# A change to a kernel

A Trainium2 kernel in raw Bass. Each change is traced through the code before it is run; then its result is given, and at the end why.

## The inputs

From the reference program:

~~~python
D_MODEL = 2048
BATCH = 1
SEQ = 256
DEPTH = 2
MEM_TOKENS = 256
EPS = 1e-6
ROPE_THETA = 10000.0
Q_BLOCK = 128
MLA_HEADS = D_MODEL // 256
QK_NOPE_DIM = 128
QK_ROPE_DIM = 64
QK_HEAD_DIM = QK_NOPE_DIM + QK_ROPE_DIM
V_HEAD_DIM = 128
Q_LORA_RANK = D_MODEL // 4
KV_LORA_RANK = D_MODEL // 8
MLA_WIDTH = MLA_HEADS * V_HEAD_DIM
CONV_WIDTH = D_MODEL // 4
CONV_K = 3
MEM_HEADS = 4
MEM_HEAD_DIM = D_MODEL // 16
MEM_WIDTH = MEM_HEADS * MEM_HEAD_DIM
MIX_WIDTH = MLA_WIDTH + CONV_WIDTH + MEM_WIDTH
IN_SPLITS = (Q_LORA_RANK, KV_LORA_RANK, QK_ROPE_DIM, CONV_WIDTH, CONV_WIDTH, CONV_WIDTH, MEM_WIDTH, MIX_WIDTH)
IN_COLS = Q_LORA_RANK + KV_LORA_RANK + QK_ROPE_DIM + 3 * CONV_WIDTH + MEM_WIDTH + MIX_WIDTH
DEPTH_2 = 1
GRID_W = 64
CTX_LEN = 256
N_MIXERS = 3
N_MOD = 6
MLP_HIDDEN = 4 * D_MODEL
NORM_EPS = 1e-6
FNET_GROUPS = 8
FNET_GROUP_DIM = D_MODEL // FNET_GROUPS
HGRN_EXPAND = 128
HGRN_HEADS = D_MODEL // HGRN_EXPAND
HGRN_DK = HGRN_EXPAND
HGRN_CHUNK = 16
def setup_inputs(seed=0):
    out = dict(first_inputs(seed))
    for name, value in second_inputs(seed + 1).items():
        if name != "x":
            out[name + "_2"] = value
    return out
def setup_inputs(seed=0):
    import zlib
    import numpy as np
    out = dict(_drawn_inputs(seed))
    spreads = {}
    factors = {'q_norm_g': 8.0, 'kv_norm_g': 8.0, 'mem_norm_g': 8.0, 'b_mod_2': 6.4, 'norm_g_2': 4.31}
    for name, (base, spread) in spreads.items():
        noise = np.random.default_rng([zlib.crc32(name.encode()), seed]).standard_normal(out[name].shape)
        drawn = base * np.exp(spread * noise) if base else spread * noise
        out[name] = __import__('jax').numpy.asarray(drawn.astype(out[name].dtype))
    for name, factor in factors.items():
        out[name] = (out[name] * factor).astype(out[name].dtype)
    return out
~~~

## The kernel

This version passes the check below. Parts that the changes do not touch are left out, as marked.

~~~python
from contextlib import ExitStack
import concourse.bass as bass
from concourse import mybir
F32 = mybir.dt.float32
F32R = mybir.dt.float32r
I32 = mybir.dt.int32
BF16 = mybir.dt.bfloat16
ALU = mybir.AluOpType
ACT = mybir.ActivationFunctionType
AX_X = mybir.AxisListType.X
P = 128
D = 2048
SEQ = 256
MT = SEQ // P
KT = D // P
DEPTH = 2
HEADS, NOPE, ROPE, VD = 8, 128, 64, 128
QHEAD = NOPE + ROPE
QL, KVL = 512, 256
QLT, KVT = QL // P, KVL // P
CW = 512
CT = CW // P
# ... lines 23 to 27 left out
C_KV = C_Q + QL
C_GB = C_KV + KVL + ROPE
C_GC = C_GB + CW
C_XIN = C_GC + CW
C_QM = C_XIN + CW
C_GATE = C_QM + MH * P
UNITW = 2048
RAW = 4
# ... lines 36 to 42 stand in the diff
    + [("gate", "FM", 512, 4, 4)] * 4 + [("wo", "TM", 512, 4, 4)] * 4
)
NG = len(GROUPS)
UNIT_AT = [sum(g[3] for g in GROUPS[:i]) for i in range(NG + 1)]
LU = UNIT_AT[-1]
LH = 2 * LU
H_AT = [2 * u for u in UNIT_AT]
G_OF = {name: i for i, name in reversed(list(enumerate(g[0] for g in GROUPS)))}
ENDED = {H_AT[g + 1]: g for g in range(NG)}
MK_END = H_AT[1] - 2
assert LU % RAW == 0 and LH % HIR == 0 and NG % 2 == 1
FN_H = DEPTH * LH
ML_H = FN_H + 32
END_H = ML_H + 4 * 64
def acc_of(g):
    return (g + 1) % 2
def group_of(s):
    return max(g for g in range(NG) if H_AT[g] <= s)
ACT_READS = [g for g in range(NG) if GROUPS[g][0] not in ("xin", "gb")]
DVE_READS = [g for g in range(NG) if GROUPS[g][0] in ("mem", "uq", "xin", "gb", "gate", "wo")]
def act_reads(l, g):
    return l * len(ACT_READS) + sum(r <= g for r in ACT_READS)
def dve_reads(l, g):
    return l * len(DVE_READS) + sum(r <= g for r in DVE_READS)
ACT0, DVE0 = act_reads(DEPTH - 1, NG - 1), dve_reads(DEPTH - 1, NG - 1)
DVE1 = DVE0 + 4
GATE_PART = (2, 0, 1, 3)
# ... lines 70 to 82 stand in the diff
MEM_HEAD = {f: LH - 10 + 2 * f for f in range(4)}
# ... lines 84 to 90 stand in the diff
    for l in range(DEPTH):
        for s in range(18, 139):
            if s not in HEAVY and s % 5:
                yield l * LH + s
    for s in range(1, 30):
        if s % 8:
# ... lines 97 to 109 left out
    for step in mod_slots():
# ... lines 111 to 132 left out
def build_program(nc, x, memt, positions, small, w_in, w_uq, w_ukv, w_mk, w_mv, w_o, post_g,
# ... lines 134 to 136 left out
    with ctx:
        origin = nc.sbuf_base + (-nc.sbuf_base) % 64
        def at(name, shape, kb, dt=F32):
            return nc.alloc_sbuf_tensor_at(name, shape, dt, offset=origin + int(kb * 1024))
        def sem(name):
            return ctx.enter_context(nc.semaphore(name))
        H = at("H", [P, 2, KT, SEQ], 0, F32R)
        Y = at("Y", [P, 2, KT, SEQ], 32, F32R)
        Hhi, Hlo, Yhi, Ylo = H[:, 0], H[:, 1], Y[:, 0], Y[:, 1]
        raw = [at(f"raw{i}", [P, UNITW], 64 + 8 * i) for i in range(RAW)]
# ... lines 147 to 149 left out
        A = 128
        qlh = at("qlh", [P, QLT, SEQ], A, F32R)
        qll = at("qll", [P, QLT, SEQ], A + 4, F32R)
        kvh = at("kvh", [P, KVT, SEQ], A + 8, F32R)
        kvl = at("kvl", [P, KVT, SEQ], A + 10, F32R)
# ... lines 155 to 158 left out
        junk = at("junk", [P, D], A, BF16)
        memr = at("memr", [P, 2, 4, SEQ], A + 4)
        rows = [at(f"rows{i}", [KT, P], A + 10 + i) for i in range(2)]
        O = at("O", [P, KT, SEQ], A + 12)
        xn = at("xn", [P, MT, D], A + 12)
        csx = at("csx", [P, MT, 2 * SEQ], A + 12)
# ... lines 165 to 176 stand in the diff
        sinT = at("sinT", [P, SEQ], A + 59)
        mrow = at("mrow", [P, SEQ], A + 60)
        pos = at("pos", [P, SEQ], A + 54, I32)
        ang = at("ang", [P, 2, SEQ], A + 55)
        mrot = at("mrot", [P, MT, P], A + 45)
        memx = at("memx", [P, KT, SEQ], 48)
# ... lines 183 to 200 left out
        ident = at("ident", [P, P], m)
        ones = at("ones", [P, 8], m + 0.5)
        gs = at("gs", [P, G_CONST], m + 0.5625)
# ... lines 204 to 211 left out
        sc = at("sc", [P, 64], m + 1.96875)
        SS, MS, RS = 0, 4, 8
        LS, LM, LR = 12, 16, 20
        NM, RSUM, RINV = 24, 28, 32
        PS = 36
# ... lines 217 to 219 left out
        banks = ctx.enter_context(nc.psum_tensor("banks", [P, 8, 512], F32))
        flat_banks = banks.rearrange("p b n -> p (b n)")
        acc = [flat_banks[:, 1024 * i:1024 * (i + 1)] for i in range(2)]
        M = [banks[:, 4 + i, :] for i in range(4)]
# ... lines 224 to 227 left out
        raw_in = [sem(f"raw_in{i}") for i in range(RAW)]
        first_in = sem("first_in")
        hi_ready, lo_ready, half_used = sem("hi_ready"), sem("lo_ready"), sem("half_used")
        acc_act, acc_dve = sem("acc_act"), sem("acc_dve")
        ident_in, x_in, small_in, post_in = map(sem, ("ident_in", "x_in", "small_in", "post_in"))
        mem_in = [sem(f"mem_in{i}") for i in range(4)]
        memr_in = [sem(f"memr_in{i}") for i in range(2)]
        vec_in, rope_in, c_in, dft_in = map(sem, ("vec_in", "rope_in", "c_in", "dft_in"))
        ones_set, pow_set = sem("ones_set"), sem("pow_set")
        rope_step, ang_ready, sin_ready, c_exp, cv_step = map(sem, ("rope_step", "ang_ready", "sin_ready", "c_exp", "cv_step"))
        sq_step, pool_step = sem("sq_step"), sem("pool_step")
# ... lines 239 to 247 stand in the diff
        row_sq, o_ss, o_rstd, x_new = map(sem, ("row_sq", "o_ss", "o_rstd", "x_new"))
        mod_in = [sem(f"mod_in{i}") for i in range(MRING)]
        mod_used, mod_T, mod_out = map(sem, ("mod_used", "mod_T", "mod_out"))
        r_ready, r_T, rows_ready, rows_out = map(sem, ("r_ready", "r_T", "rows_ready", "rows_out"))
        row_in = [sem(f"row_in{i}") for i in range(2)]
        csx_ready, ab_ps, ab_out, ab_val, f_ps, f_pq, f_mix, f_hi, f_lo = map(sem, (
            "csx_ready", "ab_ps", "ab_out", "ab_val", "f_ps", "f_pq", "f_mix", "f_hi", "f_lo"))
        x2_T, x2_rot, x2_row, x2_rowed, x2_val, x2_hi, x2_lo = map(sem, (
            "x2_T", "x2_rot", "x2_row", "x2_rowed", "x2_val", "x2_hi", "x2_lo"))
        m_cross, m_pre, m_sq, m_hi, m_lo = map(sem, ("m_cross", "m_pre", "m_sq", "m_hi", "m_lo"))
        fin_step, stored = sem("fin_step"), sem("stored")
        def flat(ap):
            return ap.rearrange("p h n -> p (h n)")
# ... lines 261 to 271 left out
        def split_hi(act, step):
# ... lines 273 to 277 left out
            nc.scalar.activation(whi[step % HIR][:, 0:n], raw[u % RAW][:, (step % 2) * n:(step % 2) * n + n],
                                 ACT.Copy).then_inc(hi_ready, 1)
        def split_lo(dve, step):
# ... lines 281 to 283 left out
            nc.vector.tensor_tensor(wlo[u % RAW][:, part], raw[u % RAW][:, part],
                                    whi[step % HIR][:, 0:n].bitcast(F32), ALU.subtract).then_inc(lo_ready, 1)
        def mm(o, a, b, start, stop):
            return nc.tensor.matmul(o, a, b, start=start, stop=stop, skip_group_check=True)
        def halves(step, width, nk):
            n = nk * width
            hi = whi[step % HIR][:, 0:n].rearrange("p (k n) -> p k n", n=width)
            lo = wlo[step // 2 % RAW][:, (step % 2) * n:(step % 2) * n + n].rearrange("p (k n) -> p k n", n=width)
            return hi, lo
        def fm_half(step, ps, act_in, cols, k0, nk, first, last, width):
            hi, lo = halves(step, width, nk)
            ah, al = act_in
            for kk in range(nk):
                k = k0 + kk
                for t, col in enumerate(cols):
                    o = ps[:, t * SEQ:(t + 1) * SEQ]
                    mm(o, col(hi[:, kk, :]), ah[:, k, :], first and kk == 0 and t % 2 == 0, False)
                    mm(o, col(hi[:, kk, :]), al[:, k, :], False, False)
                    w = mm(o, col(lo[:, kk, :]), ah[:, k, :], False, last and kk == nk - 1)
            return w
        def tm_half(step, ps, act_in, k0, nk, first, last, width):
            hi, lo = halves(step, width, nk)
            ah, al = act_in
# ... lines 307 to 313 stand in the diff
                    w = mm(o, al[:, k, tok], hi[:, kk, :], False, last and kk == nk - 1)
            return w
        def pair_half(step, b0, k0, nk, first, last):
            hi, lo = halves(step, 512, nk)
            for kk in range(nk):
                k = k0 + kk
                for t in range(4):
                    cols = slice(t * P, (t + 1) * P)
                    mm(banks[:, b0 + t, :], hi[:, kk, cols], H[:, :, k, :], first and kk == 0, False)
                    w = mm(banks[:, b0 + t, 0:SEQ], lo[:, kk, cols], Hhi[:, k, :], False, last and kk == nk - 1)
            return w
        def ukv_half(step, ps, k, first, last):
            hi, lo = halves(step, 512, 1)
            fm_half(step, ps, (kvh, kvl), [lambda w: w[:, 0:NOPE], lambda w: w[:, 256:256 + NOPE]], k, 1, first, last, 512)
            def vcols(w):
                return w[:, 0, :].rearrange("p (h c) -> p h c", h=2)[:, :, NOPE:NOPE + VD]
            for t in range(MT):
                o = ps[:, 512 + t * SEQ:512 + (t + 1) * SEQ].rearrange("p (h c) -> p h c", h=2)
                tok = slice(t * P, (t + 1) * P)
                mm(o, kvh[:, k, tok], vcols(hi), first and t == 0, False)
# ... lines 334 to 339 stand in the diff
        def mod(i):
            return modT[:, i * KT:(i + 1) * KT]
        def ng(i):
            return ngs[:, i * KT:(i + 1) * KT]
        block = ctx.enter_context(nc.Block())
# ... lines 345 to 433 left out
        def _(pool):
# ... lines 435 to 439 left out
            def rstd(s0, m0, r0, done, n=2):
# ... lines 441 to 467 left out
        def _(act):
            def square(t, n):
                nc.scalar.activation(junk[:, :], X[:, t, :], ACT.Square, scale=D ** -0.5,
                                     accum_out=sc[:, SS + 2 + t:SS + 3 + t]).then_inc(sq_step, 1)
                act.wait_ge(sq_step, n)
            def row_squares(tiles, n):
                for t in range(MT):
                    q = junk[:, t * 512 + 1024 * (n % 2):(t + 1) * 512 + 1024 * (n % 2)]
                    w = nc.scalar.activation(q, tiles[t], ACT.Square, scale=D ** -0.5,
                                             accum_out=sc[:, PS + 4 * t + n:PS + 4 * t + n + 1])
                    w.then_inc(row_sq, 1)
            def round_mem(l, f):
# ... lines 480 to 485 left out
                nc.scalar.activation(memh[:, f % 8, :], mem_tile(l, f), ACT.Copy,
                                     scale=gs[:, KT + f:KT + f + 1]).then_inc(mem_hi, 1)
            act.dma_start(pos[:, :], positions.partition_broadcast(P)).then_inc(rope_in, 16)
            act.dma_start(gs[:, :], small[0]).then_inc(small_in, 16)
            act.dma_start(ropev[:, :], rope_c).then_inc(rope_in, 16)
            act.dma_start(ident[:, :], consts).then_inc(ident_in, 16)
# ... lines 492 to 502 left out
            def ended(act, l, g):
                name = GROUPS[g][0]
                a = acc[acc_of(g)]
                i = g - G_OF[name]
                act.wait_ge(half_used, l * LH + H_AT[g + 1])
                if name == "mem":
# ... lines 509 to 529 stand in the diff
                if name == "uq":
                    act.wait_ge(rope_out, l * 5 + i + 1)
                    for b in range(4):
                        w = nc.scalar.activation(swap[32 * b:32 * b + 32, :], a[32 * (b ^ 1):32 * (b ^ 1) + 32, 512:768], ACT.Copy)
                    w.then_inc(swap_in, 1)
                    nc.scalar.activation(flat(O[:, 2 * i:2 * i + 2, :]), a[:, 0:512], ACT.Copy).then_inc(acc_act, 1)
                if name == "ukv":
                    nc.scalar.activation(V[:, :, 256 * i:256 * i + 256],
                                         a[:, 512:1024].rearrange("p (t n) -> p t n", t=MT), ACT.Copy)
                    if i == 3:
                        act.wait_ge(rope_out, l * 5 + 5)
                    nc.scalar.activation(flat(kn[:, 2 * i:2 * i + 2, :]), a[:, 0:512], ACT.Copy).then_inc(acc_act, 1)
                if name == "gate":
                    if i:
                        act.wait_ge(y_lo, l * 4 + i)
                    nc.scalar.activation(flat(gate[:, :, :]), a, ACT.Tanh, scale=0.5).then_inc(g_tanh, 1)
                    act.wait_ge(g_tanh, l * 4 + i + 1)
                    act.sem_inc(acc_act, 1)
                if name == "wo":
# ... lines 549 to 554 stand in the diff
                    split_hi(act, base + s + AHEAD)
                    if l and s == 0:
                        ended(act, l - 1, NG - 1)
                    if l == 0 and s == 10:
                        act.wait_ge(ang_ready, 1)
                        nc.scalar.activation(sinT[:, :], ang[:, 0, :], ACT.Sin).then_inc(sin_ready, 1)
                        nc.scalar.activation(cosT[:, :], ang[:, 1, :], ACT.Sin).then_inc(sin_ready, 1)
                    if l == 0 and s == 13:
                        act.wait_ge(c_in, 16)
                        nc.scalar.activation(cv[:, KT:2 * KT], cv[:, 0:KT], ACT.Exp, scale=-1.0).then_inc(c_exp, 1)
# ... lines 565 to 567 left out
                    if l == 0 and s in MSQ_AT:
# ... lines 569 to 571 left out
                        nc.scalar.activation(flat(msq[:, four_tiles, :]), flat(memx[:, four_tiles, :]), ACT.Square).then_inc(mem_sq, 1)
                    if l == 0 and s == MROW_AT + 1:
                        act.wait_ge(mem_T, 1)
                        nc.scalar.activation(mrow[:, :], M[1][:, 0:SEQ], ACT.Copy).then_inc(mem_row, 1)
                    if s == X_SQ_AT[l]:
# ... lines 577 to 582 left out
                        act.sem_inc(x_ss, 1)
                    for h in range(NH):
                        b = h % 2
                        if s == QK_AT[h]:
                            act.wait_ge(nm_ready, l * NH + h + 1)
                            scale = float(QHEAD if h < HEADS else P) ** -0.5
                            for t in range(MT):
                                w = nc.scalar.activation(prob[:, b, t, :], M[b][:, t * SEQ:(t + 1) * SEQ], ACT.Exp, scale=scale,
                                                         bias=sc[:, NM + 2 * b + t:NM + 2 * b + t + 1],
                                                         accum_out=sc[:, RSUM + 2 * b + t:RSUM + 2 * b + t + 1])
                            w.then_inc(exp_ready, 1)
                        if s == QK_AT[h] + PT_LAG:
                            act.wait_ge(PT_done, l * NH + h + 1)
                            nc.scalar.activation(flat(probT[:, :, :]), M[2], ACT.Copy).then_inc(PT_out, 1)
                        if s == QK_AT[h] + PV_LAG:
                            act.wait_ge(PV_done, l * NH + h + 1)
                            nc.scalar.activation(O[:, h if h < HEADS else h + CT, :], M[3][:, 0:SEQ], ACT.Copy).then_inc(o_out, 1)
                    for f in MEM_HEAD:
                        if s == MEM_HEAD[f] and l + 1 < DEPTH:
                            act.wait_ge(small_in, 16 * l + 32)
                            round_mem(l + 1, f)
                    if X_T_AT <= s < X_T_AT + KT // 2:
                        for f in (2 * (s - X_T_AT), 2 * (s - X_T_AT) + 1):
                            act.wait_ge(x_T, l * KT + f + 1)
# ... lines 607 to 616 stand in the diff
                        if s == H_AT[G_OF["gate"] + i + 1] + 2:
                            act.wait_ge(y_val, l * 4 + i + 1)
                            part = GATE_PART[i]
                            nc.scalar.activation(Yhi[:, 4 * part:4 * part + 4, :], gate[:, :, :], ACT.Copy).then_inc(y_hi, 1)
                    for h in range(NH):
                        b = h % 2
                        if s == QK_AT[h] + 1:
                            act.wait_ge(inv_ready, l * NH + h + 1)
                            for t in range(MT):
                                w = nc.scalar.activation(prob[:, b, t, :], prob[:, b, t, :], ACT.Copy,
                                                         scale=sc[:, RINV + 2 * b + t:RINV + 2 * b + t + 1])
# ... lines 628 to 630 left out
            nc.scalar.activation(rows[0][:, :], M[0][0:KT, 0:P], ACT.Copy).then_inc(rows_ready, 1)
# ... lines 632 to 639 left out
            for g in range(KT // 2 + 2):
                if g < KT // 2:
# ... lines 642 to 644 left out
                    nc.scalar.activation(flat(pq[:, g % 2, :, :]), bank(g), ACT.Copy).then_inc(f_pq, 1)
                if g >= 2:
                    act.wait_ge(f_mix, g - 1)
                    nc.scalar.activation(Hhi[:, 2 * g - 4:2 * g - 2, :], mix[:, g % 2, :, :], ACT.Copy).then_inc(f_hi, 1)
            for s in range(33):
                if s < 32:
                    split_hi(act, FN_H + s + AHEAD)
                if s and s % 8 == 0:
# ... lines 653 to 656 left out
                    act.sem_inc(acc_act, 1)
# ... lines 658 to 672 left out
            for q in range(4):
                base = ML_H + 64 * q
# ... lines 675 to 693 left out
        def _(dve):
            def tt(o, a, b, op):
                return nc.vector.tensor_tensor(o, a, b, op)
# ... lines 697 to 725 left out
            def mod_unit(at_step):
# ... lines 727 to 734 left out
                else:
                    dve.wait_ge(mod_used, j)
                    nc.vector.scalar_tensor_tensor(modacc[:, :], modw[j % MRING][:, :], co, modacc[:, :],
                                                   ALU.mult, ALU.add).then_inc(mod_used, 1)
            def mod_added(at_step):
                if at_step - 1 in MOD_SUM:
# ... lines 741 to 743 left out
                    tt(cols, M[3][:, MODCOL:MODCOL + 8], cols, ALU.add).then_inc(mod_out, 1)
# ... lines 745 to 754 left out
            def wo_ended(l, i):
                dve.wait_ge(post_in, 16 * l + 16)
                scaled_rows(acc[acc_of(G_OF["wo"] + i)], post, i, 2 * (4 * l + i)).then_inc(acc_dve, 1)
            def gate_ended(l, i, part_of):
                n = l * 4 + i + 1
                part = GATE_PART[i]
                own = slice(4 * part, 4 * part + 4)
                g = G_OF["gate"] + i
                if part_of == 0:
                    dve.wait_ge(g_tanh, n)
                    nc.vector.scalar_tensor_tensor(flat(gate[:, :, :]), flat(gate[:, :, :]), 1.0, acc[acc_of(g)],
                                                   ALU.add, ALU.mult).then_inc(acc_dve, 1)
                if part_of == 1:
                    dve.wait_ge(acc_dve, dve_reads(l, g))
                    dve.wait_ge(o_out, l * NH + sum(q + PV_LAG <= H_AT[g + 1] for q in QK_AT))
                    nc.vector.scalar_tensor_tensor(flat(gate[:, :, :]), flat(gate[:, :, :]), 0.5, flat(O[:, own, :]),
                                                   ALU.mult, ALU.mult).then_inc(y_val, 1)
                if part_of == 2:
                    dve.wait_ge(y_hi, n)
                    tt(Ylo[:, own, :], gate[:, :, :], Yhi[:, own, :].bitcast(F32), ALU.subtract).then_inc(y_lo, 1)
            def ended(l, g):
                name = GROUPS[g][0]
                a = acc[acc_of(g)]
# ... lines 778 to 796 stand in the diff
                    tt(o, a[:, 512:768], cosT[:, :], ALU.mult).then_inc(acc_dve, 1)
                    tt(swap[:, :], swap[:, :], sinT[:, :], ALU.mult).then_inc(rope_prod, 1)
                    dve.wait_ge(rope_prod, 5 * l + i + 2)
                    tt(o, o, swap[:, :], ALU.add).then_inc(rope_out, 1)
                    dve.wait_ge(rope_out, 5 * l + i + 2)
                if name == "xin":
                    dve.wait_ge(acc_act, act_reads(l, G_OF["gc"]))
                    nc.vector.memset(U[:, :, 0:1], 0.0)
                    nc.vector.memset(U[:, :, SEQ + 1:SEQ + 2], 0.0)
                    tt(U[:, :, 1:SEQ + 1], a.rearrange("p (t n) -> p t n", n=SEQ), O[:, HEADS:HEADS + CT, :],
                       ALU.mult).then_inc(acc_dve, 1)
                    dve.wait_ge(acc_dve, dve_reads(l, g))
                if name == "gb":
                    own = O[:, HEADS:HEADS + CT, :]
                    tt(flat(own), a, flat(own), ALU.mult).then_inc(acc_dve, 1)
# ... lines 812 to 843 stand in the diff
                    split_lo(dve, base + s + AHEAD)
                    mod_added(base + s)
                    if l and s == 0:
                        ended(l - 1, NG - 1)
                        dve.wait_ge(acc_act, act_reads(l - 1, NG - 1))
# ... lines 849 to 852 left out
                    if l == 0 and s == 11:
                        dve.wait_ge(sin_ready, 2)
                        step(nc.vector.tensor_scalar(sinT[:, :], sinT[:, :], ropev[:, 1:2], None, ALU.mult), n_rope + 1)
                        step(tt(cosT[:, :], cosT[:, :], cosT[:, :], ALU.mult), n_rope + 2)
                        step(nc.vector.tensor_scalar(cosT[:, :], cosT[:, :], -2.0, 1.0, ALU.mult, ALU.add), n_rope + 3)
                    if l == 0 and s == 14:
                        dve.wait_ge(c_exp, 1)
                        nc.vector.tensor_scalar(cv[:, KT:2 * KT], cv[:, KT:2 * KT], 1.0, None, ALU.add).then_inc(cv_step, 1)
# ... lines 861 to 863 left out
                        tt(cv[:, 2 * KT:], cv[:, 2 * KT:], cv[:, 0:KT], ALU.mult).then_inc(cv_step, 1)
                        dve.wait_ge(cv_step, 3)
                        dve.wait_ge(vec_in, 32)
                    for h in range(NH):
                        b = h % 2
                        n = l * NH + h + 1
                        if s == QK_AT[h]:
                            dve.wait_ge(S_ready, n)
# ... lines 872 to 876 left out
                        if s == QK_AT[h] + 1:
                            dve.wait_ge(exp_ready, n)
                            nc.vector.reciprocal(sc[:, RINV + 2 * b:RINV + 2 * b + 2], sc[:, RSUM + 2 * b:RSUM + 2 * b + 2]).then_inc(inv_ready, 1)
# ... lines 880 to 885 left out
                    if l == 0 and s in MSQ_AT:
                        i = MSQ_AT.index(s)
                        if i:
# ... lines 889 to 891 left out
                            tt(flat(msq[:, 0:4, :]), flat(msq[:, 0:4, :]), flat(msq[:, 4 * i:4 * i + 4, :]), ALU.add).then_inc(mem_add, 1)
                        if i == 3:
                            for n, half in ((3, 2), (4, 1)):
                                dve.wait_ge(mem_add, n)
                                tt(flat(msq[:, 0:half, :]), flat(msq[:, 0:half, :]), flat(msq[:, half:2 * half, :]), ALU.add).then_inc(mem_add, 1)
                    if l == 0 and s == MSUM_AT:
                        dve.wait_ge(mem_sum, 1)
                        nc.vector.tensor_scalar(sc[:, SS:SS + 2], M[0][:, 0:2], 1.0 / D, None, ALU.mult).then_inc(mem_ss, 1)
# ... lines 900 to 905 left out
                    if s == MK_END:
                        dve.wait_ge(half_used, base + s)
                        dve.wait_ge(mem_row, 1)
                        tt(mkT[:, :, :], acc[0].rearrange("p (t n) -> p t n", n=SEQ),
                           mrow[:, :].unsqueeze(1).broadcast_to([P, MH, SEQ]), ALU.mult).then_inc(acc_dve, 1)
                    for t in range(MT):
                        if s == X_N_AT[l] + t:
                            dve.wait_ge(x_rstd, l + 1)
                            nc.vector.tensor_scalar(xn[:, t, :], X[:, t, :], sc[:, RS + 2 + t:RS + 3 + t], None, ALU.mult).then_inc(x_xn, 1)
                    if X_T_AT <= s < X_T_AT + KT // 2:
                        for f in (2 * (s - X_T_AT), 2 * (s - X_T_AT) + 1):
                            dve.wait_ge(x_hi, l * KT + f + 1)
                            nc.vector.scalar_tensor_tensor(Hlo[:, f, :], M[f % 4][:, 0:SEQ], gs[:, f:f + 1],
# ... lines 919 to 925 stand in the diff
                        if s == H_AT[G_OF["xin"] + 1] + 1 + t:
                            o = O[:, HEADS + t, :]
                            for tap in range(3):
                                wt = gs[:, C_CONV + 3 * t + tap:C_CONV + 3 * t + tap + 1]
                                if tap == 0:
                                    w = nc.vector.tensor_scalar(o, U[:, t, 0:SEQ], wt, None, ALU.mult)
                                else:
                                    w = nc.vector.scalar_tensor_tensor(o, U[:, t, tap:tap + SEQ], wt, o, ALU.mult, ALU.add)
                                w.then_inc(conv_step, 1)
                                dve.wait_ge(conv_step, 12 * l + 3 * t + tap + 1)
# ... lines 936 to 940 left out
            dve.wait_ge(acc_act, ACT0)
            row_sums().then_inc(o_ss, 1)
            dve.wait_ge(mod_out, 6)
            tt(R[:, 0:KT], mod(2), ng(1), ALU.mult).then_inc(r_ready, 1)
# ... lines 945 to 950 left out
            for t in range(MT):
                dve.wait_ge(x_rstd, DEPTH + t + 1)
                nc.vector.tensor_scalar(csx[:, t, :], cs[:, t, :], sc[:, RS + 2 + t:RS + 3 + t], None, ALU.mult).then_inc(csx_ready, 1)
            for g in range(KT // 2):
                dve.wait_ge(ab_out, g + 1)
                tt(AB[:, 2 * g:2 * g + 2, 0], AB[:, 2 * g:2 * g + 2, 0], S1[:, 2 * g:2 * g + 2], ALU.add).then_inc(ab_val, 1)
            for g in range(KT // 2 + 2):
                if g >= 2:
                    dve.wait_ge(f_hi, g - 1)
                    tt(Hlo[:, 2 * g - 4:2 * g - 2, :], mix[:, g % 2, :, :], Hhi[:, 2 * g - 4:2 * g - 2, :].bitcast(F32),
                       ALU.subtract).then_inc(f_lo, 1)
# ... lines 962 to 1018 left out
            for q in range(4):
                base = ML_H + 64 * q
# ... lines 1021 to 1059 left out
            for t in range(MT):
                for c in (slice(0, D // 2), slice(D // 2, D)):
                    nc.vector.scalar_tensor_tensor(X[:, t, c], fin[:, t, c], sc[:, OR + t:OR + t + 1], X[:, t, c],
                                                   ALU.mult, ALU.add).then_inc(x_new, 1)
        @block.tensor
        def _(pe):
            pe.wait_ge(ident_in, 16)
            pe.wait_ge(ones_set, 1)
            def sums_read(at_step):
                n = sum(t < at_step for t in MOD_SUM)
                if n:
                    pe.wait_ge(mod_out, n)
# ... lines 1072 to 1077 left out
            for l in range(DEPTH):
                base = l * LH
                for s in range(LH):
# ... lines 1081 to 1085 left out
                    if l == 0 and s == MROW_AT:
                        pe.wait_ge(mem_rot, 1)
                        for t in range(MT):
                            i = nc.tensor.transpose(M[1][:, t * P:(t + 1) * P], mrot[:, t, :], ident[:, :])
                        i.then_inc(mem_T, 1)
                    if X_T_AT <= s < X_T_AT + KT // 2:
                        if s == X_T_AT:
                            pe.wait_ge(x_xn, 2 * l + 2)
                            pe.wait_ge(mem_row, 1)
                            sums_read(base + s)
                        for f in (2 * (s - X_T_AT), 2 * (s - X_T_AT) + 1):
                            if f >= 4:
                                pe.wait_ge(x_lo, l * KT + f - 3)
                            for t in range(MT):
# ... lines 1100 to 1118 stand in the diff
                            pe.wait_ge(PT_out, n)
                            if h >= 1:
                                pe.wait_ge(o_out, n - 1)
                            sums_read(base + s)
                            mem_head = h - HEADS
                            for kt in range(MT):
                                v = V[:, kt, h * VD:(h + 1) * VD] if h < HEADS else mv[:, kt, mem_head * P:(mem_head + 1) * P]
                                i = mm(M[3][:, 0:SEQ], v, probT[:, kt, :], kt == 0, kt == MT - 1)
                            i.then_inc(PV_done, 1)
                    for h in range(NH):
                        n = l * NH + h + 1
# ... lines 1130 to 1139 left out
                    for h in range(NH):
# ... lines 1141 to 1143 left out
                        if s == QK_AT[h]:
                            if h == 0:
                                pe.wait_ge(acc_act, act_reads(l, G_OF["xin"] - 1))
                                pe.wait_ge(rope_out, l * 5 + 5)
                                pe.wait_ge(lat[1]["lo"], l + 1)
                            if h == HEADS:
                                pe.wait_ge(acc_act, act_reads(l, G_OF["qmem"]))
                            if h >= 2:
                                pe.wait_ge(exp_ready, n - 2)
                            for t in range(MT):
                                tok = slice(t * P, (t + 1) * P)
                                o = M[b][:, t * SEQ:(t + 1) * SEQ]
                                if h < HEADS:
                                    mm(o, O[:, h, tok], kn[:, h, :], True, False)
                                    i = mm(o, qpe[:, h // 2, tok], kpe[:, h % 2, :], False, True)
                                else:
                                    i = mm(o, O[:, h + CT, tok], mkT[:, mem_head, :], True, True)
# ... lines 1161 to 1168 stand in the diff
                        mod_sums(base + s)
                    g = group_of(s)
                    name, kind, width, units, nk = GROUPS[g]
                    first, last = s == H_AT[g], s == H_AT[g + 1] - 1
                    n = nk // 2
                    k0 = (s - H_AT[g]) * n
                    step = base + s
                    if name == "mem":
                        j, v = s // 4, s // 2 % 2
                        if l and s in (0, 2):
                            pe.wait_ge(acc_act, act_reads(l - 1, NG - 2 + v))
                            pe.wait_ge(acc_dve, dve_reads(l - 1, NG - 2 + v))
                        k0 = 4 * j + s % 2 * n
                        pe.wait_ge(mem_lo, l * KT + k0 + n)
# ... lines 1183 to 1191 left out
                    if first and g > 1:
                        of = max(g - 2, 0)
                        if of in ACT_READS:
                            pe.wait_ge(acc_act, act_reads(l, of))
                        if of and of in DVE_READS:
                            pe.wait_ge(acc_dve, dve_reads(l, of))
                    if name == "qlat":
                        pe.wait_ge(x_lo, l * KT + k0 + n)
                    if name == "uq" and first:
                        pe.wait_ge(lat[0]["lo"], l + 1)
                    if name == "ukv" and first:
                        pe.wait_ge(lat[1]["lo"], l + 1)
                    if name == "wo":
                        pe.wait_ge(y_lo, l * 4 + GATE_PART.index(k0 // 4) + 1)
                    pe.wait_ge(lo_ready, step + 1)
                    a = acc[acc_of(g)]
# ... lines 1208 to 1214 stand in the diff
                        w = ukv_half(step, a, k0, first, last)
                    w.then_inc(half_used, 1)
            pe.wait_ge(acc_dve, DVE0 - 1)
            pe.wait_ge(r_ready, 1)
            pe.wait_ge(o_out, DEPTH * NH)
            nc.tensor.transpose(M[0][0:KT, 0:P], R[:, 0:KT], ident[:, :]).then_inc(r_T, 1)
            even, odd = slice(0, P + 1), slice(P + 1, SEQ)
            pe.wait_ge(acc_dve, DVE0)
            pe.wait_ge(rows_ready, 1)
            sums_read(FN_H)
# ... lines 1225 to 1243 left out
            for s in range(32):
# ... lines 1245 to 1249 left out
                if s % 8 == 0:
                    if n < 2:
                        pe.wait_ge(f_pq, 2 * n + 2)
                    else:
                        pe.wait_ge(acc_act, ACT0 + n - 1)
# ... lines 1255 to 1257 left out
                tm_half(step, acc[n % 2], (Hhi, Hlo), 2 * (s % 8), 2, s % 8 == 0, s % 8 == 7, 512).then_inc(half_used, 1)
# ... lines 1259 to 1275 left out
            for q in range(4):
                for s in range(64):
# ... lines 1278 to 1305 left out
                    k0 = 2 * (s % 8)
# ... lines 1307 to 1311 left out
def kernel(**inputs):
# ... lines 1313 to 1322 left out
    half = ROPE // 2
# ... lines 1324 to 1347 left out
~~~

## The check

Each version is built for the chip and then run in the instruction-level simulator with its race detector on. The run must end, and the outputs must be finite and agree with the reference within bounds. A version can fail by a data race, a semaphore race, a deadlock, NaN or inf, wrong values, a read of memory that it has not written, or a refusal by the build. The simulator fills memory that was never written with NaN and refuses most reads of bytes that still belong to an earlier tile.

## Change 1, to the kernel above

~~~diff
--- before.py
+++ after.py
@@ -36,7 +36,7 @@
 HIR = 4
 AHEAD = 3
 GROUPS = (
-    [("mem", "MEM", 512, 8, 4), ("qlat", "FM", 512, 4, 4), ("kvlat", "FM", 384, 4, 4),
+    [("mem", "MEM", 512, 8, 4), ("qlat", "TM", 512, 4, 4), ("kvlat", "TM", KVL + ROPE, 4, 4),
      ("gc", "FM", 512, 4, 4)]
     + [("uq", "UQ", 384, 1, 4)] * 4 + [("ukv", "UKV", 512, 1, 2)] * 4
     + [("xin", "FM", 512, 4, 4), ("gb", "FM", 512, 4, 4), ("qmem", "FM", 512, 4, 4)]
@@ -70,13 +70,13 @@
 QK_AT = [59 + 3 * h for h in range(HEADS)] + [84 + 3 * h for h in range(MH)]
 NH = HEADS + MH
 PT_LAG, PV_LAG = 4, 6
-SUM_LAG, ROT_LAG, ROW_LAG, HI_LAG = 2, 4, 7, 8
+NORM_LAG, T_LAG, HI_LAG, KPE_LAG = 2, 4, 5, 6
 C_CONV = 2 * KT + QLT + KVT
 G_CONST = C_CONV + 3 * CT + 10
 X_SQ_AT = (5, 2)
 X_N_AT = (7, 5)
 X_T_AT = 9
-LAT_AT = (H_AT[G_OF["gc"] - 1], H_AT[G_OF["gc"]] + 1)
+LAT_AT = (H_AT[G_OF["qlat"] + 1], H_AT[G_OF["kvlat"] + 1])
 MSQ_AT = (0, 1, 2, 3)
 MSUM_AT, MROW_AT = 5, 7
 MEM_AT = {f: 4 * (f // 4 - 1) + f % 4 // 2 for f in range(4, KT)}
@@ -84,7 +84,7 @@
 MCH = MODCOLS // 1024
 MRING = 3
 MOD_LEAD = 4
-M3_BUSY = {q + PV_LAG for q in QK_AT} | {LAT_AT[1] + ROW_LAG}
+M3_BUSY = {q + PV_LAG for q in QK_AT}
 HEAVY = ({31, 32, 33} | {40, 41, 42, 44, 46, 48} | set(range(64, 69)) | {72}
          | {e + i for e in (88, 96, 104, 112) for i in range(2)} | {120, 128, 136})
 def mod_slots():
@@ -165,12 +165,12 @@
         otok = at("otok", [P, MT, D], A + 12)
         qpe = at("qpe", [P, HEADS // 2, SEQ], A + 28)
         kn = at("kn", [P, HEADS, SEQ], A + 32)
-        rawlat = at("rawlat", [P, QLT + KVT, SEQ], A + 32)
+        qn = at("qn", [P, MT, QL], A + 32)
+        kvn = at("kvn", [P, MT, KVL + 2 * ROPE], A + 36)
         swap = at("swap", [P, SEQ], A + 38)
-        rot = at("rot", [P, MT, P], A + 39)
         kpe = at("kpe", [P, 2, SEQ], A + 40)
         V = at("V", [P, MT, HEADS * VD], A + 42)
-        sqlat = at("sqlat", [P, QLT + KVT, SEQ], A + 42)
+        sqlat = at("sqlat", [P, MT, QL], A + 42, BF16)
         mkT = at("mkT", [P, MH, SEQ], A + 50)
         mv = at("mv", [P, MT, MH * P], A + 54)
         cosT = at("cosT", [P, SEQ], A + 58)
@@ -239,9 +239,9 @@
         mem_sq, mem_add, mem_sum, mem_ss, mem_rstd, mem_rot, mem_T, mem_row, mem_hi, mem_lo = map(sem, (
             "mem_sq", "mem_add", "mem_sum", "mem_ss", "mem_rstd", "mem_rot", "mem_T", "mem_row", "mem_hi", "mem_lo"))
         x_ss, x_rstd, x_xn, x_T, x_hi, x_lo = map(sem, ("x_ss", "x_rstd", "x_xn", "x_T", "x_hi", "x_lo"))
-        LN = ("raw", "sq", "sum", "ss", "rstd", "rot", "row", "val", "hi", "lo")
+        LN = ("ss", "rstd", "norm", "T", "hi", "lo")
         lat = [{n: sem(f"{w}_{n}") for n in LN} for w in ("q", "kv")]
-        swap_in, rope_prod, rope_out, conv_step = map(sem, ("swap_in", "rope_prod", "rope_out", "conv_step"))
+        kpe_T, swap_in, rope_prod, rope_out, conv_step = map(sem, ("kpe_T", "swap_in", "rope_prod", "rope_out", "conv_step"))
         S_ready, mx_ready, nm_ready, exp_ready, inv_ready, P_ready, PT_done, PT_out, PV_done, o_out = map(sem, (
             "S_ready", "mx_ready", "nm_ready", "exp_ready", "inv_ready", "P_ready", "PT_done", "PT_out", "PV_done", "o_out"))
         g_tanh, y_val, y_hi, y_lo = map(sem, ("g_tanh", "y_val", "y_hi", "y_lo"))
@@ -307,7 +307,7 @@
             for kk in range(nk):
                 k = k0 + kk
                 for t in range(MT):
-                    o = ps[:, t * width:(t + 1) * width]
+                    o = ps[:, t * 512:t * 512 + width]
                     tok = slice(t * P, (t + 1) * P)
                     mm(o, ah[:, k, tok], hi[:, kk, :], first and kk == 0, False)
                     mm(o, ah[:, k, tok], lo[:, kk, :], False, False)
@@ -334,6 +334,8 @@
                 mm(o, kvh[:, k, tok], vcols(lo), False, False)
                 w = mm(o, kvl[:, k, tok], vcols(hi), False, last)
             return w
+        def latent_tile(w, k):
+            return M[2 * w + k // 2][:, k % 2 * SEQ:(k % 2 + 1) * SEQ]
         four = [lambda w, t=t: w[:, t * P:(t + 1) * P] for t in range(4)]
         def mem_tile(l, f):
             return memx[:, f, :] if l == 0 else memr[:, f // 4 % 2, f % 4, :]
@@ -509,21 +511,12 @@
                     for t in range(MT):
                         w = nc.scalar.activation(mv[:, t, :], a[:, t * 512:(t + 1) * 512], ACT.Copy, scale=sc[:, RS + t:RS + t + 1])
                     w.then_inc(acc_act, 1)
-                if name == "qlat":
-                    nc.scalar.activation(flat(rawlat[:, 0:QLT, :]), a, ACT.Copy).then_inc(lat[0]["raw"], 1)
-                    nc.scalar.activation(flat(sqlat[:, 0:QLT, :]), a, ACT.Square).then_inc(lat[0]["sq"], 1)
-                    act.wait_ge(lat[0]["sq"], l + 1)
-                    act.sem_inc(acc_act, 1)
-                if name == "kvlat":
-                    nc.scalar.activation(flat(rawlat[:, QLT:, :]), a[:, 0:512], ACT.Copy).then_inc(lat[1]["raw"], 1)
-                    nc.scalar.activation(flat(sqlat[:, QLT:, :]), a[:, 0:512], ACT.Square).then_inc(lat[1]["sq"], 1)
-                    for b in range(4):
-                        h = 32 * (b % 2)
-                        nc.scalar.activation(kpe[32 * b:32 * b + 32, b // 2, :], a[h:h + 32, 512:768], ACT.Copy)
-                        w = nc.scalar.activation(swap[32 * b:32 * b + 32, :], a[32 - h:64 - h, 512:768], ACT.Copy)
-                    w.then_inc(swap_in, 1)
-                    act.wait_ge(swap_in, 5 * l + 1)
-                    act.sem_inc(acc_act, 1)
+                if name in ("qlat", "kvlat"):
+                    w, n = (0, QL) if name == "qlat" else (1, KVL)
+                    for t in range(MT):
+                        i = nc.scalar.activation(sqlat[:, t, 0:n], a[:, t * 512:t * 512 + n], ACT.Square, scale=n ** -0.5,
+                                                 accum_out=sc[:, LS + 2 * w + t:LS + 2 * w + t + 1])
+                    i.then_inc(lat[w]["ss"], 1)
                 if name in ("gc", "qmem"):
                     h = HEADS if name == "gc" else HEADS + CT
                     nc.scalar.activation(flat(O[:, h:h + CT, :]), a, ACT.Copy).then_inc(acc_act, 1)
@@ -549,6 +542,26 @@
                     row_squares([a[:, t * 512:(t + 1) * 512] for t in range(MT)], i)
                     act.wait_ge(row_sq, 2 * (4 * l + i) + 2)
                     act.sem_inc(acc_act, 1)
+            def latent_normed(l, w):
+                act.wait_ge(lat[w]["rstd"], l + 1)
+                a = acc[acc_of(G_OF["qlat"] + w)]
+                o, n = ((qn, QL), (kvn, KVL))[w]
+                for t in range(MT):
+                    i = nc.scalar.activation(o[:, t, 0:n], a[:, t * 512:t * 512 + n], ACT.Copy, scale=sc[:, LR + 2 * w + t:LR + 2 * w + t + 1])
+                if w:
+                    for t in range(MT):
+                        i = nc.scalar.activation(kvn[:, t, n:].rearrange("p (e c) -> p e c", e=2),
+                                                 a[:, t * 512 + n:t * 512 + n + ROPE].unsqueeze(1).broadcast_to([P, 2, ROPE]), ACT.Copy)
+                i.then_inc(lat[w]["norm"], 1)
+                act.wait_ge(lat[w]["norm"], l + 1)
+                act.sem_inc(acc_act, 1)
+            def latent_hi(l, w, nt):
+                hi = (qlh, kvh)[w]
+                for k in range(nt):
+                    if k % 2 == 0:
+                        act.wait_ge(lat[w]["T"], l * nt // 2 + k // 2 + 1)
+                    r = (QLT if w else 0) + k
+                    nc.scalar.activation(hi[:, k, :], latent_tile(w, k), ACT.Copy, scale=gs[:, 2 * KT + r:2 * KT + r + 1]).then_inc(lat[w]["hi"], 1)
             for l in range(DEPTH):
                 base = l * LH
                 for s in range(LH):
@@ -607,10 +620,17 @@
                             nc.scalar.activation(Hhi[:, f, :], M[f % 4][:, 0:SEQ], ACT.Copy,
                                                  scale=gs[:, f:f + 1]).then_inc(x_hi, 1)
                     for w, nt in ((0, QLT), (1, KVT)):
+                        if s == LAT_AT[w] + NORM_LAG:
+                            latent_normed(l, w)
                         if s == LAT_AT[w] + HI_LAG:
-                            act.wait_ge(lat[w]["val"], l + 1)
-                            o, i = (qlh, 0) if w == 0 else (kvh, QLT)
-                            nc.scalar.activation(flat(o[:, :, :]), flat(rawlat[:, i:i + nt, :]), ACT.Copy).then_inc(lat[w]["hi"], 1)
+                            latent_hi(l, w, nt)
+                    if s == LAT_AT[1] + KPE_LAG - 1:
+                        act.wait_ge(kpe_T, l + 1)
+                        if l:
+                            act.wait_ge(S_ready, l * NH)
+                        for b in range(4):
+                            w = nc.scalar.activation(swap[32 * b:32 * b + 32, :], M[0][32 * (b ^ 1):32 * (b ^ 1) + 32, 0:SEQ], ACT.Copy)
+                        w.then_inc(swap_in, 1)
                     if s in ENDED:
                         ended(act, l, ENDED[s])
                     for i in range(4):
@@ -778,19 +798,6 @@
                 i = g - G_OF[name]
                 if g in DVE_READS and name != "mem":
                     dve.wait_ge(half_used, l * LH + H_AT[g + 1])
-                if name == "kvlat":
-                    dve.wait_ge(swap_in, 5 * l + 1)
-                    for e in range(2):
-                        half = slice(64 * e, 64 * e + 64)
-                        nc.vector.memset(kpe[64 - 64 * e:128 - 64 * e, e, :], 0.0)
-                        tt(kpe[half, e, :], kpe[half, e, :], cosT[half, :], ALU.mult)
-                    tt(swap[:, :], swap[:, :], sinT[:, :], ALU.mult).then_inc(rope_prod, 1)
-                    dve.wait_ge(rope_prod, 5 * l + 1)
-                    for e in range(2):
-                        half = slice(64 * e, 64 * e + 64)
-                        w = tt(kpe[half, e, :], kpe[half, e, :], swap[half, :], ALU.add)
-                    w.then_inc(rope_out, 1)
-                    dve.wait_ge(rope_out, 5 * l + 1)
                 if name == "uq":
                     dve.wait_ge(swap_in, 5 * l + i + 2)
                     o = qpe[:, i, :]
@@ -812,32 +819,27 @@
                     dve.wait_ge(acc_dve, dve_reads(l, g))
                 if name == "wo":
                     wo_ended(l, i)
-            def latent(l, w, nt, s):
-                r0 = QLT * w
-                own = rawlat[:, r0:r0 + nt, :]
-                s0 = LAT_AT[w]
-                if s == s0 + SUM_LAG:
-                    dve.wait_ge(lat[w]["sum"], l + 1)
-                    nc.vector.tensor_scalar(sc[:, LS + 2 * w:LS + 2 * w + 2], M[2 * w][:, 0:2], 1.0 / (nt * P), None,
-                                            ALU.mult).then_inc(lat[w]["ss"], 1)
-                if s == s0 + ROT_LAG:
-                    dve.wait_ge(lat[w]["rstd"], l + 1)
-                    for t in range(MT):
-                        i = nc.vector.tensor_scalar(rot[:, t, :], ident[:, :], 0.0, sc[:, LR + 2 * w + t:LR + 2 * w + t + 1],
-                                                    ALU.mult, ALU.add)
-                    i.then_inc(lat[w]["rot"], 1)
-                if s == s0 + ROW_LAG:
-                    dve.wait_ge(lat[w]["raw"], l + 1)
-                    dve.wait_ge(lat[w]["row"], l + 1)
-                    for k in range(nt):
-                        gain = gs[:, 2 * KT + r0 + k:2 * KT + r0 + k + 1]
-                        i = nc.vector.scalar_tensor_tensor(own[:, k, :], own[:, k, :], gain, M[2 * w + 1][:, 0:SEQ],
-                                                           ALU.mult, ALU.mult)
-                    i.then_inc(lat[w]["val"], 1)
-                if s == s0 + HI_LAG:
-                    dve.wait_ge(lat[w]["hi"], l + 1)
-                    hi, lo = ((qlh, qll), (kvh, kvl))[w]
-                    tt(flat(lo[:, :, :]), flat(own), flat(hi[:, :, :]).bitcast(F32), ALU.subtract).then_inc(lat[w]["lo"], 1)
+            def latent_rest(l, w, nt):
+                lo, hi = ((qll, qlh), (kvl, kvh))[w]
+                for k in range(nt):
+                    dve.wait_ge(lat[w]["hi"], l * nt + k + 1)
+                    r = (QLT if w else 0) + k
+                    i = nc.vector.scalar_tensor_tensor(lo[:, k, :], latent_tile(w, k), gs[:, 2 * KT + r:2 * KT + r + 1],
+                                                       hi[:, k, :].bitcast(F32), ALU.mult, ALU.subtract)
+                i.then_inc(lat[w]["lo"], 1)
+            def rotary_keys(l):
+                dve.wait_ge(swap_in, 5 * l + 1)
+                for e in range(2):
+                    half = slice(64 * e, 64 * e + 64)
+                    nc.vector.memset(kpe[64 - 64 * e:128 - 64 * e, e, :], 0.0)
+                    tt(kpe[half, e, :], M[0][half, 0:SEQ], cosT[half, :], ALU.mult)
+                tt(swap[:, :], swap[:, :], sinT[:, :], ALU.mult).then_inc(rope_prod, 1)
+                dve.wait_ge(rope_prod, 5 * l + 1)
+                for e in range(2):
+                    half = slice(64 * e, 64 * e + 64)
+                    w = tt(kpe[half, e, :], kpe[half, e, :], swap[half, :], ALU.add)
+                w.then_inc(rope_out, 1)
+                dve.wait_ge(rope_out, 5 * l + 1)
             for l in range(DEPTH):
                 base = l * LH
                 for s in range(LH):
@@ -919,7 +921,10 @@
                                                            Hhi[:, f, :].bitcast(F32), ALU.mult, ALU.subtract).then_inc(x_lo, 1)
                     mod_step(base + s)
                     for w, nt in ((0, QLT), (1, KVT)):
-                        latent(l, w, nt, s)
+                        if s == LAT_AT[w] + HI_LAG:
+                            latent_rest(l, w, nt)
+                    if s == LAT_AT[1] + KPE_LAG:
+                        rotary_keys(l)
                     if s in ENDED:
                         ended(l, ENDED[s])
                     for t in range(CT):
@@ -1100,19 +1105,19 @@
                                 i = nc.tensor.transpose(M[f % 4][:, t * P:(t + 1) * P], xn[:, t, f * P:(f + 1) * P], ident[:, :])
                             i.then_inc(x_T, 1)
                     for w, nt in ((0, QLT), (1, KVT)):
-                        s0 = LAT_AT[w]
-                        if s == s0 + SUM_LAG:
-                            pe.wait_ge(lat[w]["sq"], l + 1)
-                            for t in range(MT):
-                                for k in range(nt):
-                                    i = mm(M[2 * w][:, t:t + 1], sqlat[:, QLT * w + k, t * P:(t + 1) * P], ones[:, 0:1], k == 0, k == nt - 1)
-                            i.then_inc(lat[w]["sum"], 1)
-                        if s == s0 + ROW_LAG:
-                            pe.wait_ge(lat[w]["rot"], l + 1)
-                            sums_read(base + s)
-                            for t in range(MT):
-                                i = nc.tensor.transpose(M[2 * w + 1][:, t * P:(t + 1) * P], rot[:, t, :], ident[:, :])
-                            i.then_inc(lat[w]["row"], 1)
+                        if s == LAT_AT[w] + T_LAG:
+                            pe.wait_ge(lat[w]["norm"], l + 1)
+                            pe.wait_ge(x_lo, (l + 1) * KT)
+                            for k in range(nt):
+                                for t in range(MT):
+                                    i = nc.tensor.transpose(latent_tile(w, k)[:, t * P:(t + 1) * P], (qn, kvn)[w][:, t, k * P:(k + 1) * P], ident[:, :])
+                                if k % 2:
+                                    i.then_inc(lat[w]["T"], 1)
+                            if w:
+                                pe.wait_ge(lat[0]["lo"], l + 1)
+                                for t in range(MT):
+                                    i = nc.tensor.transpose(M[0][:, t * P:(t + 1) * P], kvn[:, t, KVL:], ident[:, :])
+                                i.then_inc(kpe_T, 1)
                     for h in range(NH):
                         n = l * NH + h + 1
                         if s == QK_AT[h] + PV_LAG:
@@ -1161,8 +1166,6 @@
                             i.then_inc(S_ready, 1)
                     if base + s in MOD_SUM:
                         pe.wait_ge(x_lo, (l + 1) * KT)
-                        if s > LAT_AT[1] + ROW_LAG:
-                            pe.wait_ge(lat[1]["val"], l + 1)
                         heads = sum(q + PV_LAG < s for q in QK_AT)
                         if heads:
                             pe.wait_ge(o_out, l * NH + heads)
@@ -1208,7 +1211,7 @@
                     if kind == "FM":
                         w = fm_half(step, a, (Hhi, Hlo), four[0:width // P], k0, n, first, last, width)
                     elif kind == "TM":
-                        w = tm_half(step, a, (Yhi, Ylo), k0, n, first, last, width)
+                        w = tm_half(step, a, (Yhi, Ylo) if name == "wo" else (Hhi, Hlo), k0, n, first, last, width)
                     elif kind == "UQ":
                         w = fm_half(step, a, (qlh, qll), four[0:3], k0, n, first, last, width)
                     else:
~~~

### Trace

1. Hunks in order.
 - GROUPS: qlat and kvlat become "TM", with kvlat at width 320.
 - Lags and `LAT_AT` change to (24, 32), and `M3_BUSY` loses one step.
 - SBUF: `qn`, `kvn` and a BF16 `sqlat` replace `rawlat`, `rot` and the old `sqlat`.
 - Semaphores: `LN` is cut to six names and `kpe_T` is added.
 - `tm_half` places tile t at `t * 512`; `latent_tile` maps w, k onto banks M[0], M[1], M[2].
 - ACT: squares with `accum_out`, then `latent_normed`, `latent_hi` and the `swap` copies from M[0].
 - DVE: `latent_rest` and `rotary_keys`.
 - PE: latent transposes into M, a rotary transpose into M[0], one wait removed from MOD_SUM, and the H operand for TM.

2. Step numbers. The half starts are mem 0, qlat 16, kvlat 24, gc 32, uq 40, ukv 48, xin 56, and LH is 144. With the new lags, norm is at 26/34, transposes at 28/36, hi and lo at 29/37, the swap copies at 37 and `rotary_keys` at 38.

3. Does width 320 break the tile layout? `o = ps[:, t * 512:t * 512 + width]` gives banks 0 and 1 of the accumulator, 320 columns each, and the start flag falls once in each bank. For wo the width is 512, so nothing moves. A half of kvlat is 2*320 = 640 elements, well inside a 2048-element unit. The load lines are left out.

4. SBUF overlaps, relative to A: `qn` is 32..36 KiB, `kvn` is 2*384*4 = 3 KiB at 36..39, `swap` is 38..39, `kn` is 32..40, and `sqlat` is 42..44 under `V`. Can the swap copy at step 37 spoil `kvn[:, 1]`? ACT first runs `act.wait_ge(kpe_T, l + 1)`, which PE raises after its last read of `kvn`. In layer 1, `kvn` is written at step 34, long after ACT's `rope_out` wait of `l*5+5` in ukv 3. `kn` at step 50 follows the same `kpe_T` wait. `sqlat` is reused by kvlat only after ACT waited for the q rstd, which depends on `ss`. These overlaps are ordered.

5. Statistics. `Square` with `scale=n ** -0.5` and `accum_out` gives the mean directly, where the old path scaled a sum by 1/(nt*P). `ss` rises once a layer as before, so the Pool count is unchanged. The Pool body is left out.

6. Accumulator release. `acc_act` counts in layer 0: mem 1, qlat 2 (step 26), kvlat 3 (step 34), gc 4 (step 40). PE at gc (step 32) needs `act_reads` of qlat = 2, and uq 0 (step 40) needs kvlat = 3. ACT's split at step 26 fills half 29, which needs half 25 used, and PE has done that before its `norm` wait at 28. No cycle appears. At 36 PE waits for `lat[0]["lo"]`, raised by DVE at 29. ACT at 37 waits for `kpe_T`, issued at the top of PE step 36. All waits point backward.

7. Rotary keys. `kvn[:, t, 256:384]` holds the 64 raw columns twice, so the transposed M[0] has them on partitions 0..63 and 64..127. `swap` quadrant b takes quadrant b^1: b=2 takes 96..127, which equals raw rows 32..63, as the removed code did. DVE reads M[0] only after `swap_in`, so ACT has left that bank. The layer 1 write of `kpe` follows DVE's own `S_ready` waits for layer 0. The values match.

8. PE writes into M banks. At 28, PE waits `x_lo >= (l+1)*KT`, so every x tile in M[0..3] has been read. The k=2,3 transposes write M[1] while ACT may read M[0]: different banks. The rotary transposes overwrite M[0] after `lat[0]["lo"]`, which follows both readers. QK into M[0] at 59 waits for `rope_out` 5. M[2] is covered by the `lat[1]["lo"]` wait at ukv. M[3] no longer holds a latent row, so the removed `val` wait protects nothing now.

9. ACT and DVE on one bank. `latent_tile(w, k)` returns `M[2 * w + k // 2][:, k % 2 * SEQ:...]`. For w=0: k=0 is M[0] columns 0..255, k=1 is M[0] columns 256..511, and k=2,3 are the halves of M[1]. For w=1: k=0,1 are the halves of M[2].

 In `latent_hi`, ACT reads k=0 and raises `hi` to 1, then reads k=1 at once, since its `T` wait is only on even k. In `latent_rest`, DVE passes `wait_ge(hi, l * nt + k + 1)` = 1 and reads M[0] columns 0..255. Does any line keep DVE's k=0 read from ACT's k=1 read? ACT waits for nothing from DVE between the two, and DVE waits only for `hi` = 1. Nothing orders them. Both cover all 128 partitions of one bank.

10. Is that pair a fault although both only read? The Trainium skill's page "PSUM — Partial Sum Buffer" says that any two different engines on one bank and quadrant at once raise `PSUM_COLLISION`, with ScalarE read against VectorE read included, disjoint columns too, and that colliding reads return wrong data. The kept x path uses `M[f % 4]`, a whole bank per tile, so ACT on f+1 and DVE on f stay apart. In uq, ACT reads bank 1 before `swap_in` and then moves to bank 0. The new packing loses that separation.

11. Middle and last trips. With k=2 and `hi` = 3, DVE reads M[1] low while ACT reads M[1] high. For w=1, k=0 against k=1 in M[2] repeats it at step 37, and layer 1 repeats all three pairs. DVE reaches step 29 near ACT, because its split depends on ACT's split, so a real overlap in time is likely.

12. Remaining places. Every new PE, ACT and DVE operand sits in a memory its engine can reach, and no narrow dtype is written to PSUM. `qll` and `kvl` share bytes with `memr`, whose layer reads finish well before 29. The residual `M*g - hi` is the same form as for x.

13. Weighing. Counts, overlaps and values hold up. The one open place is the unordered ACT and DVE reads of one PSUM bank in `latent_hi` and `latent_rest`, first met at step 29 of layer 0. The forecast is a bank conflict reported as a race. The doubt left is whether the detector counts two reads.

Verdict before the run: it fails with a data race (chance of passing: 36 in 100).

### Result

The version failed with a data race.

~~~text
PsumBankConflict: PSUM bank conflict (core 0): DVE READ(banks) and the earlier Activation READ(banks) both use PSUM bank 4, partitions 0-31, and nothing orders them: the earlier instruction is Activation instruction #90 and engine DVE is only synchronized with Activation instructions through #89.
Prior Instruction I-1399 : ACT Activation out=[dt.float32r@qlh_64_set+256:[[1024, 128], [1, 256]]] in=[dt.float32@banks_set+2304:[[4096, 128], [1, 256]], 0, dt.float32@gs_119_set+33:[[60, 128], [1, 1]], 0] func=ActivationFunctionType.Copy  update:S[q_hi]++1
Current Instruction I-4028 : DVE TensorScalarPtr wait:S[q_hi]>=1 out=[dt.float32r@qll_65_set:[[1024, 128], [1, 256]]] in=[dt.float32@banks_set+2048:[[4096, 128], [1, 256]], dt.float32@gs_119_set+32:[[60, 128], [1, 1]], dt.float32@qlh_64_set:[[1024, 128], [1, 256]]] op0=AluOpType.mult reverse0=False op1=AluOpType.subtract reverse1=False apply_transpose=False is_tensor_scalar_addr=False is_scalar_tensor_tensor=True is_tensor_tensor_scan=False negate_second_output=False 
~~~

## Trying a fix

Steps 9 to 11 found it. Activation instruction #90, at banks offset 2304, is `latent_hi` with k=1. The DVE read at offset 2048 is `latent_rest` with k=0, released by `q_hi` at 1, Activation's #89. Both tiles lie in PSUM bank 4, M[0]. The cure makes DVE wait for a bank's second `hi`.

~~~diff
--- before.py
+++ after.py
@@ -823,5 +823,5 @@
                 lo, hi = ((qll, qlh), (kvl, kvh))[w]
                 for k in range(nt):
-                    dve.wait_ge(lat[w]["hi"], l * nt + k + 1)
+                    dve.wait_ge(lat[w]["hi"], l * nt + k // 2 * 2 + 2)
                     r = (QLT if w else 0) + k
                     i = nc.vector.scalar_tensor_tensor(lo[:, k, :], latent_tile(w, k), gs[:, 2 * KT + r:2 * KT + r + 1],
~~~

For q the waits become 2, 2, 4, 4 and for kv 2, 2, plus `l * nt`, so ACT has left each bank before DVE reads it, while M[0] and M[1] may still be read side by side. Both tile counts are even, so every wait is met, and `latent_hi` waits for nothing from DVE, so no cycle arises. The rotary reads of M[0] are already ordered by `swap_in`. The doubt left is a later fault that the first message hid. Chance of passing: 84 in 100.

The patched version passed the check.

The run confirms that the doubled wait closes the conflict, and that no later fault was hidden behind it in the simulator; the patched version was not run on a chip. The patch cures the fault. It gives up DVE's overlap with ACT inside one bank. The wait on odd k repeats the one before it. Another place to mend would be `latent_tile`, with a bank per tile; that was not tried, and the four q tiles would then need M[3] too, which the modulation sums and the PV products use.

## Why change 1 failed

The rule, in the message and in the Trainium skill's "PSUM — Partial Sum Buffer", is that two engines must not use one bank and quadrant at once, reads included. Before the change, ACT and DVE took both residual operands from SBUF (`rawlat`, `qlh`, `kvh`), and only DVE read the row in `M[2 * w + 1]`. By that page, an overlap on a chip raises `PSUM_COLLISION` and colliding reads return wrong data.

The trace in hindsight. The verdict was right. Step 9 decided it by finding both engines in one bank with a wait that covers only the first tile. Step 10 supplied the rule that reads count, and step 13 placed the first conflict at step 29 of layer 0.

The first run settles the doubt in step 13 about two reads. The patched version keeps all the other changed lines and passes, so the simulator accepts the overlaps and waits of steps 4, 6 and 8. Steps 3 and 5 leaned on left-out lines for the loads and the Pool body, and the pass shows no fault there.

To carry over. When a change packs two tiles into one PSUM bank and hands them from one engine to another tile by tile, check that some wait orders every access by one engine before or after each access by the other to the same bank and quadrant, even if the columns differ and both only read.
